# A change to a kernel

A Trainium2 kernel in raw Bass. Each change is traced through the code before it is run; then its result is given, and at the end why.

## The inputs

From the reference program:

~~~python
D_MODEL = 2048
BATCH = 1
SEQ = 256
DEPTH = 1
RMS_EPS = 1e-6
ATTN_HEADS = 16
ATTN_HEAD_DIM = 128
Q_LORA = 512
KV_LORA = 256
IDX_HEADS = 16
IDX_DIM = 64
INDEX_TOPK = 256
Q_BLOCK = 128
SSM_EXPAND = 2
SSM_INNER = SSM_EXPAND * D_MODEL
SSM_HEAD_DIM = 64
SSM_HEADS = SSM_INNER // SSM_HEAD_DIM
SSM_GROUPS = 8
SSM_HEADS_PER_GROUP = SSM_HEADS // SSM_GROUPS
SSM_STATE = 128
SSM_CONV = 4
SSM_CONV_DIM = SSM_INNER + 2 * SSM_GROUPS * SSM_STATE
SSM_CHUNK = 256
PEER_HEADS = 8
PEER_NKEYS = 128
PEER_EXPERTS = PEER_NKEYS * PEER_NKEYS
PEER_KEY_DIM = 128
PEER_TOPK = 16
PEER_BLOCK = 128
IN_WIDTHS = (Q_LORA, KV_LORA, IDX_DIM, IDX_HEADS, SSM_INNER, SSM_CONV_DIM, SSM_HEADS, D_MODEL, D_MODEL)
IN_WIDTH = sum(IN_WIDTHS)
IN_OFFSETS = tuple(int(o) for o in np.cumsum(IN_WIDTHS)[:-1])
kernel_name = "hybrid_dsa_mamba2_peer_block"
_drawn_inputs = setup_inputs
def setup_inputs(seed: int = 0) -> dict:
    key = jax.random.key(seed)
    ks = jax.random.split(key, 26)
    L = DEPTH
    f32 = jnp.float32
    def nrm(k, shape, fan_in):
        return jax.random.normal(k, shape, f32) * (fan_in ** -0.5)
    def gain(k, n):
        return 1.0 + 0.02 * jax.random.normal(k, (L, n), f32)
    dt0 = jnp.exp(jax.random.uniform(ks[13], (L, SSM_HEADS), f32, minval=float(np.log(1e-3)), maxval=float(np.log(1e-1))))
    return {
        "x": jax.random.normal(ks[0], (BATCH, SEQ, D_MODEL), f32),
        "g_norm1": gain(ks[1], D_MODEL),
        "w_in": nrm(ks[2], (L, D_MODEL, IN_WIDTH), D_MODEL),
        "g_cq": gain(ks[3], Q_LORA),
        "g_ckv": gain(ks[4], KV_LORA),
        "w_uq": nrm(ks[5], (L, Q_LORA, ATTN_HEADS * ATTN_HEAD_DIM), Q_LORA),
        "w_ukv": nrm(ks[6], (L, KV_LORA, ATTN_HEADS * 2 * ATTN_HEAD_DIM), KV_LORA),
        "g_qn": gain(ks[7], ATTN_HEAD_DIM),
        "g_kn": gain(ks[8], ATTN_HEAD_DIM),
        "w_iq": nrm(ks[9], (L, Q_LORA, IDX_HEADS * IDX_DIM), Q_LORA),
        "w_o_attn": nrm(ks[10], (L, ATTN_HEADS * ATTN_HEAD_DIM, D_MODEL), ATTN_HEADS * ATTN_HEAD_DIM),
        "conv_w": nrm(ks[11], (L, SSM_CONV, SSM_CONV_DIM), SSM_CONV),
        "conv_b": 0.02 * jax.random.normal(ks[12], (L, SSM_CONV_DIM), f32),
        "dt_bias": dt0 + jnp.log(-jnp.expm1(-dt0)),
        "a_log": jnp.log(jax.random.uniform(ks[14], (L, SSM_HEADS), f32, minval=1.0, maxval=16.0)),
        "d_skip": 1.0 + 0.1 * jax.random.normal(ks[15], (L, SSM_HEADS), f32),
        "g_ssm": gain(ks[16], SSM_INNER),
        "w_o_ssm": nrm(ks[17], (L, SSM_INNER, D_MODEL), SSM_INNER),
        "w_out": nrm(ks[18], (L, D_MODEL, D_MODEL), D_MODEL),
        "g_norm2": gain(ks[19], D_MODEL),
        "w_peer_q": nrm(ks[20], (L, D_MODEL, PEER_HEADS * 2 * PEER_KEY_DIM), D_MODEL),
        "peer_keys": nrm(ks[21], (L, PEER_HEADS, 2, PEER_NKEYS, PEER_KEY_DIM), PEER_KEY_DIM),
        "peer_u": nrm(ks[22], (L, PEER_EXPERTS, D_MODEL), D_MODEL),
        "peer_v": nrm(ks[23], (L, PEER_EXPERTS, D_MODEL), PEER_HEADS),
    }
def setup_inputs(seed=0):
    import zlib
    import numpy as np
    out = dict(_drawn_inputs(seed))
    spreads = {}
    factors = {'g_cq': 3.142,
     'g_ckv': 5.605,
     'g_qn': 6.281,
     'g_kn': 7.519,
     'g_ssm': 16.726,
     'conv_b': 3.958,
     'g_norm2': 7.468}
    for name, (base, spread) in spreads.items():
        noise = np.random.default_rng([zlib.crc32(name.encode()), seed]).standard_normal(out[name].shape)
        drawn = base * np.exp(spread * noise) if base else spread * noise
        out[name] = __import__('jax').numpy.asarray(drawn.astype(out[name].dtype))
    for name, factor in factors.items():
        out[name] = (out[name] * factor).astype(out[name].dtype)
    return out
~~~

## The kernel

This version passes the check below. Parts that the changes do not touch are left out, as marked.

~~~python
from contextlib import ExitStack
import concourse.bass as bass
from concourse import mybir
ALU = mybir.AluOpType
ACT = mybir.ActivationFunctionType
AX = mybir.AxisListType
F32 = mybir.dt.float32
F32R = mybir.dt.float32r
I32 = mybir.dt.int32
BF16 = mybir.dt.bfloat16
U32 = mybir.dt.uint32
P = 128
BANK = 512
PIECE_KC = 2
RING = 4
AHEAD = RING - 1
U_RING = 4
# ... lines 18 to 23 stand in the diff
HOT = 8
HOT_RING = 4
CHUNK = 16
NEG = -1.0e30
FAR = 3.0e38
TAKEN = -3.4e38
EPS = 1e-6
RSQRT_MAGIC = float(0x5F3759DF)
class Steps:
    def __init__(self, eng, sem):
        self.eng, self.sem, self.n, self.offset = eng, sem, 0, 0
    def mark(self, instruction):
        instruction.then_inc(self.sem, 1)
        self.n += 1
        return self.n
    def wait(self, n=None):
        self.eng.wait_ge(self.sem, self.offset + (self.n if n is None else n))
    def wait_apart(self, passed):
        self.wait()
        self.eng.sem_inc(passed, 1)
# ... lines 44 to 50 left out
def hybrid_block(nc, x, g_norm1, w_in, g_cq, g_ckv, w_uq, w_ukv, g_qn, g_kn, w_iq, w_o_attn,
                 conv_w, conv_b, dt_bias, a_log, d_skip, g_ssm, w_o_ssm, w_out,
                 g_norm2, w_peer_q, peer_keys, peer_u, peer_v, out):
    T, D = x.shape[1], x.shape[2]
    NT = T // P
# ... lines 56 to 62 left out
    SH = dt_bias.shape[1]
    INNER = g_ssm.shape[1]
    SG = 8
# ... lines 66 to 72 left out
    NK = peer_keys.shape[3]
    PK = 16
# ... lines 75 to 84 left out
    KP = KC // PIECE_KC
# ... lines 86 to 104 left out
    top = [(nc.sbuf_base + 63) // 64 * 64]
    most = [0]
    def sb(name, shape, dtype=F32):
        size = 4
        for s in shape[1:]:
            size *= s
        t = nc.alloc_sbuf_tensor_at(name, shape, dtype, offset=top[0])
        top[0] += (size + 31) // 32 * 32
        most[0] = max(most[0], top[0])
        return t
    ident = sb("ident", [P, P])
    r_ident_end = top[0]
# ... lines 117 to 119 left out
    ones = sb("ones", [P, P])
    r_consts = top[0]
# ... lines 122 to 134 left out
    r_act = top[0]
# ... lines 136 to 170 left out
    top[0] = r_qi
# ... lines 172 to 174 left out
    top[0] = r_attn_end
# ... lines 176 to 178 left out
    top[0] = r_after_bc
    x_sb = sb("x_sb", [P, NT, D])
    x_junk = sb("x_junk", [P, D])
    rows = sb("rows", [P, 3, P])
    cqn = sb("cqn", [P, NT, QL])
    assert top[0] <= r_after_attn
    top[0] = r_attn_end
    ckvn = sb("ckvn", [P, NT, KVL])
    kidx2 = sb("kidx2", [P, NT, 2, IDXD])
    sp = sb("sp", [P, 8, NT * SH])
    x_junk2 = sb("x_junk2", [P, D])
    qi_lo = sb("qi_lo", [P, IDXH * IDXD // P, T], F32R)
    top[0] = r_after_bc
# ... lines 192 to 212 left out
    UNITS = NT * PH
    top[0] = r_after_y
# ... lines 215 to 217 left out
    top[0] = r_keys
# ... lines 219 to 221 left out
    top[0] = r_bc
# ... lines 223 to 226 left out
    top[0] = r_after_bc
# ... lines 228 to 230 left out
    sc_first = sb("sc_first", [P, 2 * PH, NK])
    top_v = sb("top_v", [P, 2, 2, PK])
    top_i = sb("top_i", [P, 2, 2, PK], U32)
    top_f = sb("top_f", [P, 2, 2, PK])
    pair_i = sb("pair_i", [P, 2, PK], U32)
    pair_hl = sb("pair_hl", [P, 2, 2, PK], U32)
    pair_f = sb("pair_f", [P, 2, 2, PK])
    block_ident = sb("block_ident", [P, GROUP])
    part = sb("part", [P, 2, 2, PK])
# ... lines 240 to 243 left out
    eid = sb("eid", [P, UNITS, PK], U32)
    gate = sb("gate", [P, UNITS, PK])
# ... lines 246 to 248 left out
    gm_s = sb("gm_s", [P, 2, PK // 4, 4])
    gate_m = sb("gate_m", [P, UNITS, PK])
    iota_k = sb("iota_k", [P, NK])
# ... lines 252 to 258 stand in the diff
    top[0] = r_after_y
    dense_head = sb("dense_head", [P, DENSE_HEAD, T])
    assert top[0] <= r_keys
    top[0] = r_sc_first
    dense_tail = sb("dense_tail", [P, DENSE_TAIL, T])
    assert top[0] <= r_sc_first + 2 * PH * NK * 4
    top[0] = r_act + (U_RING + V_RING) * 4 * D
    dense_last = sb("dense_last", [P, DENSE - DENSE_HEAD - DENSE_TAIL, T])
    assert top[0] <= r_after_bc
# ... lines 268 to 272 left out
    top[0] = r_after_bc
    h2_t = sb("h2_t", [P, KC, T])
    r_dense = top[0]
    dense_raw = sb("dense_raw", [P, 2, D])
    top[0] = r_after_bc
    x1_back = sb("x1_back", [P, NT, D])
    top[0] = r_dense
    hot = sb("hot", [P, HOT_RING, HOT, NK])
    top[0] = r_keys + NT * D * 4
    r_keys_t = top[0]
    u_t = sb("u_t", [P, 2, TURN * P])
    dot_junk = sb("dot_junk", [P, D], BF16)
    top[0] = r_keys
    hot_gate = sb("hot_gate", [P, 2, CHUNK, DENSE])
    top[0] = r_late
    pick_hl = sb("pick_hl", [P, 2, UNITS * PK], U32)
    pick_hlf = sb("pick_hlf", [P, 2, UNITS * PK])
    pick_t = sb("pick_t", [P, 6, P])
    assert top[0] <= r_late + 2 * PH * NK * 4
    top[0] = r_late
    assert r_dense + HOT_RING * HOT * NK * 4 <= r_sc_first
# ... lines 294 to 305 stand in the diff
    assert r_v == r_act + 2 * KC * T * 4 and 2 * D * 4 == RING * PIECE_KC * BANK * 4
    assert U_RING * D * 4 <= 2 * KC * T * 4
    assert top[0] <= r_after_bc and most[0] <= nc.sbuf_usable_end, most[0]
    with ExitStack() as ctx:
        def sem(name):
            return ctx.enter_context(nc.semaphore(name))
# ... lines 312 to 314 left out
        pair_d = ctx.enter_context(nc.psum_tensor("pair_d", [P, 2, BANK], F32))
# ... lines 316 to 322 left out
        small_free_act = sem("small_free_act")
# ... lines 324 to 331 left out
        dve_passed = sem("dve_passed")
# ... lines 333 to 380 left out
        u_landed = [sem(f"u_landed{i}") for i in range(U_RING)]
# ... lines 382 to 389 left out
        merged = sem("merged")
        summed = sem("summed")
        stored = sem("stored")
        spilled = sem("spilled")
# ... lines 394 to 399 stand in the diff
        ut_copied = sem("ut_copied")
        ut_used = sem("ut_used")
        d_taken = sem("d_taken")
# ... lines 403 to 422 left out
        G_U, G_ACT, G_DVE = 4, 2, 2
        sf_act_g, sf_dve_g = sf_act_j + J * J_ACT, sf_dve_j + J * J_DVE
        U_late = U_ssm + SG * G_U
        sf_act_l, sf_dve_l = sf_act_g + SG * G_ACT, sf_dve_g + SG * G_DVE
# ... lines 427 to 435 left out
        BC0_AT = (4, 9, 14)
        POOL_SPLITS = KP + 3
        FIRST_TOP = KP
# ... lines 439 to 444 stand in the diff
        def last_top(u):
            return top_units(u) and top_units(u)[-1] == UNITS - 1
        V_IN_U = PK * (UNITS - 1)
        FIRST_V_AT = (PK - 3, PK - 1)
        V_PAIRS = V_IN_U - 4
        def v_ring(n):
            return n if n < V_IN_U else n - U_RING
        def v_groups(n):
            return n // 4 + 1 if n < V_PAIRS else V_PAIRS // 4 + (n - V_PAIRS) // 2 + 1
        def v_freed(r):
            return v_groups(r if r < V_IN_U else r + U_RING)
        def v_slot(n):
            if V_IN_U <= n < V_IN_U + U_RING:
                return u_slots[:, n - V_IN_U, :]
            return v_slots[:, v_ring(n) % V_RING, :]
        def v_landing(n):
            if V_IN_U <= n < V_IN_U + U_RING:
                return u_landed[n - V_IN_U], (PK * UNITS // U_RING + 1) * 16
            return v_landed[v_ring(n) % V_RING], (v_ring(n) // V_RING + 1) * 16
        U_TURNS = D // (TURN * P)
        CHUNKS = T // CHUNK
        HOTS = CHUNK // HOT
# ... lines 467 to 515 left out
        def _(sp):
            for t in range(NT):
                sp.dma_start(x_sb[:, t, :], x[0, t * P:(t + 1) * P, :]).then_inc(x_landed[t], 16)
            def piece(n, local, w, row0, col0, width=BANK):
# ... lines 520 to 522 left out
                src = w[0, bass.ds(row0, PIECE_KC * P), bass.ds(col0, width)]
                sp.dma_start(w_raw[:, slot, :, 0:width],
                             src.rearrange("(k p) n -> p k n", p=P)).then_inc(raw_landed[slot], 16)
# ... lines 526 to 528 left out
            def gate_block(n, local, g):
                for j in range(KP):
# ... lines 531 to 533 left out
                    for b in range(2):
                        src = w_in[0, j * PIECE_KC * P:(j + 1) * PIECE_KC * P,
                                   bass.ds(g * half + (c_gate + b * D), half)]
                        sp.dma_start(w_raw[:, slot, :, b * half:(b + 1) * half],
                                     src.rearrange("(k p) n -> p k n", p=P)).then_inc(raw_landed[slot], 16)
            full_block(n_first, 0, w_in, c_cq, QL)
            for j in range(KP):
                n = n_first + KP + j
                piece(n, n, w_in, j * PIECE_KC * P, c_ckv, IN2 - SH)
                src = w_in[0, j * PIECE_KC * P:(j + 1) * PIECE_KC * P, c_dt:c_dt + SH]
                sp.dma_start(w_raw[:, n % RING, :, IN2 - SH:IN2],
                             src.rearrange("(k p) n -> p k n", p=P)).then_inc(raw_landed[n % RING], 16)
            for i, v in enumerate((dt_bias, a_log, d_skip)):
                sp.dma_start(steps_bc[:, i, :], v[0:1, :].broadcast_to([P, SH])).then_inc(steps_landed, 16)
# ... lines 548 to 562 left out
            for i, (b, k) in enumerate(YA_ORDER):
# ... lines 564 to 575 left out
            for i in range(4 * KP):
                piece(n_pq + i, i, w_peer_q, i % KP * PIECE_KC * P, i // KP * BANK)
                if i == RING + 2:
                    sp.wait_ge(acc_free_dve, af_dve_l + 4)
# ... lines 580 to 587 stand in the diff
                    sp.wait_ge(ut_full, U_TURNS * (i - 1))
                dense_block(peer_u, i)
            sp.wait_ge(ut_used, U_TURNS * DENSE)
            sp.wait_ge(spilled, 16 * NT)
# ... lines 592 to 594 left out
            for i in range(DENSE):
# ... lines 596 to 600 left out
            for c in range(4):
                cols = slice(c * BANK, (c + 1) * BANK)
# ... lines 603 to 606 left out
        def _(pool):
            steps = Steps(pool, pool_step)
            def select(t, pattern, base, channel, fill):
                steps.wait()
# ... lines 611 to 619 left out
            steps.wait()
# ... lines 621 to 630 left out
            steps.wait()
# ... lines 632 to 637 left out
            for n in range(n_bc0, n_bc0 + POOL_SPLITS):
                slot = n % RING
                pool.wait_ge(hi_split, n + 1)
                pool.tensor_tensor(w_lo[:, slot, :, :], w_raw[:, slot, :, :], w_hi[:, slot, :, :].bitcast(F32),
                                   ALU.subtract).then_inc(lo_split, 1)
            with pool.Fori(0, J - 1) as j:
                pool.wait_ge(acc_free_dve, j * J_AD + af_dve_j)
                pool.tensor_copy(conv_g[:, :, :], taps[:, :, bass.ds(j * 4 + (XC + 4), 4)]).then_inc(conv_g_ready, 1)
# ... lines 646 to 649 left out
            steps.wait()
# ... lines 651 to 655 left out
            with pool.Fori(0, SG) as g:
                pool.wait_ge(small_free_dve, g * G_DVE + sf_dve_g)
                pool.dma_start(cum_row[:, :, :].rearrange("p h t -> p (h t)"),
                               cum_dram[bass.ds(g, 1), :].broadcast_to([P, GH * T])).then_inc(cum_landed, 16)
                pool.tensor_copy(conv_g[:, :, :], taps[:, :, bass.ds(g * 4, 4)]).then_inc(group_ready, 1)
                pool.tensor_copy(bc_g[:, :, :], bc_pairs[:, :, bass.ds(g, 1), :].rearrange("p k g t -> p k (g t)")).then_inc(group_ready, 1)
                pool.tensor_copy(per_head_g[:, :, :], per_head[:, :, bass.ds(g * GH, GH)]).then_inc(group_ready, 1)
                pool.tensor_copy(gain_g[:, :], columns[:, bass.ds(g * 4 + (5 * CC + KC), 4)]).then_inc(group_ready, 1)
                pool.wait_ge(group_ready, g * 4 + 4)
                pool.wait_ge(small_free_act, g * G_ACT + (sf_act_g + G_ACT))
                for t in range(NT):
                    pool.tensor_tensor(y_skip[:, t, :].rearrange("p (h c) -> p h c", c=SHD),
                                       x_tok[:, t, :].rearrange("p (h c) -> p h c", c=SHD),
                                       per_head_g[:, 4, :].unsqueeze(2).broadcast_to([P, GH, SHD]),
                                       ALU.mult).then_inc(skip_ready, 1)
                pool.wait_ge(acc_free_act, g * 2 + (af_act_g + 2))
                ya_cols = ya[:, :, bass.ds(g * (BANK // 2), BANK // 2)]
                pool.tensor_tensor(ya_cols, ya_cols, gate_a[:, :, :], ALU.mult).then_inc(gated_a, 1)
            pool.wait_ge(gated_a, SG)
            for d in range(4):
                cols = slice(d * BANK, (d + 1) * BANK)
                pool.wait_ge(acc_free_dve, af_dve_l - 4 + d + 1)
                steps.mark(pool.tensor_tensor(yb[:, :, cols], yb[:, :, cols], gate_b[:, :, cols], ALU.mult))
                steps.wait()
                pool.tensor_tensor(ya[:, :, cols], ya[:, :, cols], yb[:, :, cols], ALU.add).then_inc(mixed, 1)
# ... lines 681 to 685 left out
            pool.dma_start(gain2[:, :], g_norm2[0:1, :].broadcast_to([P, D])).then_inc(late_landed[2], 16)
            def gather_u(u, k):
                n = PK * u + k
                if n >= U_RING:
                    pool.wait_ge(u_free, n - U_RING + 1)
# ... lines 691 to 697 stand in the diff
                    pool.wait_ge(lo_split, n_all - 2 * (1 - n))
                elif n < 6:
                    pool.wait_ge(w_used, n_all - 2 * (1 - n % 2))
# ... lines 701 to 703 left out
                if V_IN_U <= n < V_IN_U + U_RING:
                    pool.wait_ge(u_free, PK * UNITS - U_RING + n - V_IN_U + 1)
                    pool.sem_inc(pool_passed, 1)
                elif n >= V_RING:
                    pool.wait_ge(v_free, v_freed(v_ring(n) - V_RING))
# ... lines 709 to 715 stand in the diff
            steps.wait()
            pool.sem_inc(pool_passed, 1)
            pool.tensor_copy(iota_k[:, :], iota_ki[:, :]).then_inc(iota_ready, 1)
# ... lines 719 to 745 left out
        def _(act):
# ... lines 747 to 764 left out
            def vec(i, row, v):
                n = v.shape[0]
                act.dma_start(rows[row:row + n, i, :], v).then_inc(rows_landed, 16)
# ... lines 768 to 829 left out
            for h in range(IDXH):
# ... lines 831 to 833 left out
                act.activation(relu[:, h % 2].rearrange("p t s -> p (t s)"), small[:, (U_idx + h) % 2, :],
                               ACT.Relu).then_inc(small_free_act, 1)
# ... lines 836 to 854 left out
            def trip(j, last=False):
# ... lines 856 to 876 left out
                for k, (dst, gain) in enumerate(((q_t, q_gain), (q_t, q_gain), (k_t, k_gain), (k_t, k_gain))):
# ... lines 878 to 881 left out
                    act.activation(dst[:, 2 * (k % 2):2 * (k % 2) + 2, :].rearrange("p h t -> p (h t)"),
                                   small[:, k % 2, :], ACT.Copy, scale=gain).then_inc(small_free_act, 1)
# ... lines 884 to 912 left out
            act.activation(cum_heads[:, :], pair_d[0:SH, 0, 0:T], ACT.Copy, scale=-1.0).then_inc(cum_copied, 1)
# ... lines 914 to 918 left out
            with act.Fori(0, SG) as g:
# ... lines 920 to 946 left out
                for t in range(NT):
                    full(use(t))
                    act.activation(x_tok[:, t, :], small[:, t, :], ACT.Copy).then_inc(small_free_act, 1)
# ... lines 950 to 973 left out
            for n in range(4 * KP):
# ... lines 975 to 978 left out
                if b == 1 and k < 2:
                    for r in (2 * k, 2 * k + 1):
                        full(U_late + 8 + r)
                        act.activation(keys_t[:, 4 * r:4 * r + 4, :].rearrange("p c k -> p (c k)"),
                                       small[:, r % 2, :], ACT.Copy).then_inc(small_free_act, 1)
# ... lines 984 to 994 left out
            def spread_part(units, q):
                per = 16 * len(units) // 4
                for n in range(per * q, per * (q + 1)):
                    u = units[n // 16]
                    if n == 0:
                        act.wait_ge(unit_ids, units[-1] + 1)
# ... lines 1001 to 1003 left out
            def query_scores(b):
                for t in range(NT):
                    full(U_late + 20 + NT * b + t)
                    act.activation(sc[t][:, 4 * b:4 * b + 4, :].rearrange("p c k -> p (c k)"),
                                   small[:, t, :], ACT.Copy, scale=rstd[:, t:t + 1]).then_inc(small_free_act, 1)
# ... lines 1009 to 1051 left out
            def dense_block(b):
# ... lines 1053 to 1059 left out
                act.activation(dense_a(b, slice(0, T)), pair_d[:, 0, b % 2 * T:(b % 2 + 1) * T], ACT.Gelu).then_inc(d_taken, 1)
# ... lines 1061 to 1069 left out
            def hot_of(j):
# ... lines 1071 to 1081 left out
                act.activation(hot[:, j % HOT_RING, :, :], hot[:, j % HOT_RING, :, :], ACT.Relu, scale=-1.0,
                               bias=iota_k[:, 1:2]).then_inc(hot_ready, 1)
# ... lines 1084 to 1112 left out
        def _(dve):
            steps = Steps(dve, dve_step)
            def split(at):
# ... lines 1116 to 1118 left out
                dve.tensor_tensor(w_lo[:, slot, :, 0:w], w_raw[:, slot, :, 0:w], w_hi[:, slot, :, 0:w].bitcast(F32),
                                  ALU.subtract).then_inc(lo_split, 1)
# ... lines 1121 to 1123 left out
            def step(instruction):
                steps.mark(instruction)
                steps.wait()
# ... lines 1127 to 1136 left out
            def conv_taps(acc_sb, ps, biased, first=None):
                dve.wait_ge(conv_biased, biased)
                for back in range(1, TAPS):
# ... lines 1140 to 1148 left out
                    if back < TAPS - 1:
                        steps.wait()
# ... lines 1151 to 1165 left out
            dve.sem_inc(x_rstd, 1)
# ... lines 1167 to 1176 left out
            for n in range(2 * KP + 1):
# ... lines 1178 to 1189 left out
                if n == 2 * KP - 1:
# ... lines 1191 to 1203 left out
                    steps.wait()
# ... lines 1205 to 1207 left out
            for b in range(2):
                dve.wait_ge(acc_free_act, b + 1)
                blocks = slice(4 * b, 4 * b + 4)
                dve.tensor_tensor(qi_lo[:, blocks, :].rearrange("p c t -> p (c t)"),
                                  (A, pair_d)[b][:, :, :].rearrange("p b n -> p (b n)"),
                                  qi_hi[:, blocks, :].bitcast(F32).rearrange("p c t -> p (c t)"),
                                  ALU.subtract).then_inc(qi_split, 1)
                if b == 0:
                    dve.wait_ge(small_full, U_first + 4)
                    step(dve.tensor_copy(ki_hi[:, :], small[:, (U_first + 3) % 2, 0:T]))
                    dve.tensor_tensor(ki_lo[:, :], small[:, (U_first + 3) % 2, 0:T], ki_hi[:, :].bitcast(F32),
                                      ALU.subtract).then_inc(small_free_dve, 1)
# ... lines 1220 to 1243 left out
            for h in range(IDXH):
                dve.wait_ge(small_free_act, h + 1)
# ... lines 1246 to 1257 left out
            dve.tensor_tensor(da_split[:, 2:4, :], sp[:, 6, :].rearrange("p (t h) -> p t h", t=NT),
                              da_split[:, 0:2, :].bitcast(F32), ALU.subtract).then_inc(da_lo, 1)
# ... lines 1260 to 1278 left out
            def trip(j, last=False):
# ... lines 1280 to 1286 left out
                dve.tensor_reduce(ss[:, 0:8], sq[:, :, :], AX.X, ALU.add).then_inc(sq_used, 1)
# ... lines 1288 to 1290 left out
                dve.tensor_reduce(ss[:, 8:16], sq[:, :, :], AX.X, ALU.add).then_inc(sq_used, 1)
# ... lines 1292 to 1301 left out
                steps.wait()
# ... lines 1303 to 1305 left out
                for pair in range(2):
                    for h in (2 * pair, 2 * pair + 1):
# ... lines 1308 to 1316 left out
                        steps.wait()
# ... lines 1318 to 1332 left out
                for r in range(2):
                    dve.wait_ge(turned_hi, j * 2 + (T_j + r + 1))
                    heads = bass.ds(j * 4 + 2 * r, 2)
                    dve.tensor_tensor(attn_lo[:, heads, :], A[:, r, :].rearrange("p (h t) -> p h t", h=2),
                                      attn_hi[:, heads, :].bitcast(F32), ALU.subtract).then_inc(acc_free_dve, 1)
# ... lines 1338 to 1348 left out
            with dve.Fori(0, SG) as g:
# ... lines 1350 to 1352 left out
                def delays(first, n):
                    for i in range(first, first + n):
                        dve.scalar_tensor_tensor(mix_t[:, i, 0:2 * P], cum_row[:, i, :], per_head_g[:, 0, i:i + 1],
                                                 past[:, 0:2 * P], ALU.add, ALU.min)
                        dve.scalar_tensor_tensor(mix_t[:, i, 2 * P:3 * P], cum_row[:, i, P:2 * P],
                                                 per_head_g[:, 1, i:i + 1], past[:, 2 * P:3 * P],
                                                 ALU.add, ALU.min).then_inc(delayed, 1)
# ... lines 1360 to 1377 left out
                for t in range(NT):
                    dve.wait_ge(small_free_act, g * G_ACT + (sf_act_g + t + 1))
# ... lines 1380 to 1387 left out
                for t in range(NT):
                    dve.wait_ge(skip_ready, g * NT + (t + 1))
                    dve.tensor_tensor(y_skip[:, t, :], y_skip[:, t, :], pair_d[:, t, :], ALU.add).then_inc(y_taken, 1)
# ... lines 1391 to 1407 left out
                for d in range(4):
# ... lines 1409 to 1411 left out
                    ps = (A, B, A, pair_d)[d]
                    dve.tensor_tensor(yb[:, :, d * BANK:(d + 1) * BANK], yb[:, :, d * BANK:(d + 1) * BANK],
                                      ps[:, :, :], ALU.add).then_inc(acc_free_dve, 1)
# ... lines 1415 to 1421 left out
            for n in range(4 * KP):
# ... lines 1423 to 1428 left out
                if k == KP - 1:
                    done(dve, At(n_wout + n))
                    if b == 0:
                        dve.wait_ge(late_landed[0], 16 * NT)
# ... lines 1433 to 1438 stand in the diff
                all_units = slice(units[0], units[0] + n)
                def wait():
                    steps.wait_apart(dve_passed)
                def best16(k, vals, idxs, tables):
                    e = slice(8 * k, 8 * k + 8)
                    for v, tb in zip(vals, tables):
                        steps.mark(dve.max(v[:, e], tb))
                    wait()
                    for v, ix, tb in zip(vals, idxs, tables):
                        steps.mark(dve.max_index(ix[:, e], v[:, e], tb))
                        if k == 0:
                            steps.mark(dve.match_replace(tb, v[:, e], tb, TAKEN))
                keys_of = [(u, c) for u in range(n) for c in range(2)]
                dve.wait_ge(small_free_act, sf_act_l + 4 + NT * ((h + n - 1) // 2) + t + 1)
                for k in range(2):
                    best16(k, [top_v[:, u, c, :] for u, c in keys_of], [top_i[:, u, c, :] for u, c in keys_of],
# ... lines 1455 to 1460 stand in the diff
                                             top_v[:, 0:n, 1, :].unsqueeze(2).broadcast_to([P, n, PK, PK]), ALU.add))
                wait()
                for k in range(2):
                    best16(k, [pair_v[:, u % 8, :] for u in units], [pair_i[:, u, :] for u in range(n)],
                           [cand[:, u, :, :].rearrange("p i j -> p (i j)") for u in range(n)])
                    between()
                    wait()
                dve.tensor_scalar(g_max[:, all_units], pair_v[:, now, 0], -1.0, None, ALU.mult).then_inc(top_ready, n)
                steps.mark(dve.tensor_scalar(pair_hl[:, 0:n, 0, :], pair_i[:, 0:n, :], 4, None, ALU.logical_shift_right))
                steps.mark(dve.tensor_scalar(pair_hl[:, 0:n, 1, :], pair_i[:, 0:n, :], PK - 1, None, ALU.bitwise_and))
                wait()
                steps.mark(dve.tensor_copy(pair_f[:, 0:n, :, :], pair_hl[:, 0:n, :, :]))
                between()
                wait()
                for u in range(n):
                    steps.mark(dve.tensor_tensor((cand, pick)[u][:, :, :, :],
                                                 pair_f[:, u, :, :].unsqueeze(3).broadcast_to([P, 2, PK, PK]),
                                                 iota16[:, :].unsqueeze(1).unsqueeze(1).broadcast_to([P, 2, PK, PK]),
                                                 ALU.is_equal))
                wait()
                for u in range(n):
                    steps.mark(dve.tensor_tensor((cand, pick)[u][:, :, :, :], (cand, pick)[u][:, :, :, :],
                                                 top_f[:, u, :, :].unsqueeze(2).broadcast_to([P, 2, PK, PK]), ALU.mult))
                wait()
                for u in range(n):
                    for c in range(2):
# ... lines 1487 to 1493 stand in the diff
                    i = PK * u + k
                    dve.wait_ge(u_landed[i % U_RING], (i // U_RING + 1) * 16)
                    slot = u_slots[:, i % U_RING, :]
                    if i == PK:
                        dve.wait_ge(small_free_act, sf_act_l + 4 + 4 * NT)
                    if i >= PK:
                        dve.wait_ge(u_free, i)
                    dve.tensor_tensor_reduce(dot_junk[:, :] if i >= PK else slot, slot, h2[:, u // PH, :], 1.0, 0.0,
                                             ALU.mult, ALU.add, dots[:, u % 2, k:k + 1]).then_inc(u_free, 1)
                    after_dot(i)
            def scale_gates(units):
                n = slice(units[0], units[-1] + 1)
                dve.wait_ge(gate_exp, units[-1] + 1)
                dve.wait_ge(unit_ids, units[-1] + 1)
# ... lines 1508 to 1514 stand in the diff
                dve.tensor_tensor(share_s[:, u % 2, :, :], gelu_s[:, u % 2, :, :], gm_s[:, u % 2, :, :],
                                  ALU.mult).then_inc(shared, 1)
                if u >= 2:
                    dve.wait_ge(v_free, 4 * (u - 1))
                dve.wait_ge(shared, u + 1)
                dve.tensor_tensor(weight[:, u % 2, :, :, :].rearrange("p q g i -> p (q g) i"),
                                  block_ident[:, :].unsqueeze(1).broadcast_to([P, PK, GROUP]),
                                  share_s[:, u % 2, :, :].rearrange("p q g -> p (q g)").unsqueeze(2)
                                  .broadcast_to([P, PK, GROUP]), ALU.mult).then_inc(weighed, 1)
# ... lines 1524 to 1527 left out
            def add_first():
                for i, ps in enumerate((A, B)):
                    cols = x1_back[:, 0, i * 2 * BANK:(i + 1) * 2 * BANK]
                    dve.tensor_tensor(cols, cols, ps[:, :, :].rearrange("p b n -> p (b n)"),
                                      ALU.add).then_inc(merged, 1)
            def merge_dense():
                dve.wait_ge(dense_used, DENSE)
                dve.wait_ge(merged, 2)
# ... lines 1536 to 1544 stand in the diff
                now = slice(CHUNK * k % P, CHUNK * k % P + CHUNK)
                t = CHUNK * k // P
                hg = hot_gate[:, k % 2, :, :]
                if k == 0:
                    dve.wait_ge(picks_back, 2)
# ... lines 1550 to 1556 stand in the diff
                t, first = HOT * j // P, HOT * j % P
                if j < HOT_RING:
                    dve.wait_ge(ut_full, U_TURNS * DENSE)
                if j >= HOT_RING:
                    dve.wait_ge(hot_used, j - HOT_RING + 1)
                dve.tensor_tensor(hot[:, j % HOT_RING, :, :],
                                  pick_t[:, 2 + t, first:first + HOT].unsqueeze(2).broadcast_to([P, HOT, NK]),
                                  iota_n[:, :].unsqueeze(1).broadcast_to([P, HOT, NK]),
                                  ALU.is_equal).then_inc(hot_made, 1)
            def weigh_dense(c):
                if c == 0:
                    dve.wait_ge(d_taken, DENSE)
                dve.wait_ge(hot_used, HOTS * (c + 1))
                tokens = slice(CHUNK * c, CHUNK * (c + 1))
                gates = gate_bank(c)[:, 0:CHUNK * DENSE].rearrange("p (t b) -> p b t", b=DENSE)
# ... lines 1572 to 1588 left out
            def merge_last():
                for c in range(4):
                    dve.wait_ge(summed, c + 1)
                    cols = x1_back[:, 1, c * BANK:(c + 1) * BANK]
                    dve.tensor_tensor(cols, cols, (small, pair_d)[c // 2][:, c % 2, :], ALU.add).then_inc(merged, 1)
# ... lines 1594 to 1598 left out
            for n in range(FIRST_TOP + 1):
# ... lines 1600 to 1602 left out
                if n == 2:
                    dve.wait_ge(x1_squared, 4 * NT)
                    step(dve.tensor_reduce(ss[:, 0:NT], ss[:, 8:16].rearrange("p (t d) -> p t d", d=4), AX.X, ALU.add))
                    rsqrt(NT, D)
                    dve.sem_inc(rstd2_ready, 1)
                    dve.wait_ge(late_landed[2], 16)
                    dve.wait_ge(small_free_act, sf_act_l + 4)
                    dve.wait_ge(acc_free_dve, af_dve_l + 4)
                if 3 <= n < 3 + NT:
# ... lines 1612 to 1617 stand in the diff
            dve.wait_ge(h2_ready, NT)
            dotted = [0]
            def ticked_dot():
                some_dots(0, dotted[0], 1)
# ... lines 1622 to 1661 left out
        def _(pe):
# ... lines 1663 to 1701 left out
            transpose_to(small[:, 0, 4 * CC:COLS], rows[0:n_vec, 2, :], n_vec).then_inc(small_full, 1)
# ... lines 1703 to 1735 left out
            for h in range(IDXH):
# ... lines 1737 to 1739 left out
                if h >= 2:
                    pe.wait_ge(small_free_act, h - 1)
# ... lines 1742 to 1751 left out
            pe.wait_ge(small_free_act, IDXH)
# ... lines 1753 to 1762 left out
            def trip(j, last=False):
                def at(k):
                    return At(n_attn + (J - 1) * J_P + k) if last else At(n_attn + k, j, J_P)
                def act_free(n):
                    pe.wait_ge(small_free_act, j * J_ACT + (sf_act_j + n))
# ... lines 1768 to 1857 left out
            with pe.Fori(0, SG) as g:
                def at(k):
                    return At(n_ssm + k, g, G_P)
                def act_free(n):
                    pe.wait_ge(small_free_act, g * G_ACT + (sf_act_g + n))
# ... lines 1863 to 1908 left out
            def turn_keys(r):
                if r >= 2:
                    pe.wait_ge(small_free_act, sf_act_l + r - 1)
# ... lines 1912 to 1922 left out
            for n in range(4 * KP):
# ... lines 1924 to 1936 left out
                if b and k in X1_AT:
                    if n == KP + X1_AT[0]:
                        pe.wait_ge(small_free_act, sf_act_l + 4)
                    turn_x1(2 * (b - 1) + X1_AT.index(k))
            def key_scores(b):
                pe.wait_ge(acc_free_act, af_act_l + b + 1)
                for t in range(NT):
                    if b:
                        pe.wait_ge(small_free_act, sf_act_l + 4 + NT * (b - 1) + t + 1)
                    for c in range(4):
                        ins = pe.matmul(small[:, t, c * NK:(c + 1) * NK], qp[:, b % 2, c, t * P:(t + 1) * P],
                                        keys_t[:, 4 * b + c, :], start=True, stop=True)
                    ins.then_inc(small_full, 1)
            for n in range(4 * KP):
# ... lines 1951 to 1959 left out
                    pe.wait_ge(acc_free_act, af_act_l + b - 1)
                piece(At(n_pq + n), BANK, (A, B)[b % 2], q_act_hi, q_act_lo, PIECE_KC * k, k == 0, k == KP - 1, True)
                if n < 2:
# ... lines 1963 to 1968 stand in the diff
                    pe.wait_ge(h2_copied, r - 1)
                for i in range(2):
                    for t in range(NT):
# ... lines 1972 to 1974 left out
            def dense_dots(b):
                def turn_u(c):
# ... lines 1977 to 1979 left out
                    for i in range(TURN):
                        first = (TURN * c + i) * P
                        ins = transpose_to(small[:, n % 2, i * P:(i + 1) * P], dense_raw[:, b % 2, first:first + P])
                    ins.then_inc(ut_full, 1)
                pe.wait_ge(dense_landed[b % 2], (b // 2 + 1) * 16)
# ... lines 1985 to 2009 left out
            def dense_gates(c):
                if c == 0:
                    pe.wait_ge(d_taken, DENSE)
# ... lines 2013 to 2029 left out
            def dense_sums(i, t):
                if t == 0:
                    if i == 0:
                        pe.wait_ge(a_ready, len(dense_parts) * CHUNKS)
                    pe.wait_ge(dense_landed[i % 2], (DENSE // 2 + i // 2 + 1) * 16)
# ... lines 2035 to 2057 left out
            pe.wait_ge(small_free_act, sf_act_l + 4 + 4 * NT)
            for u in range(UNITS):
# ... lines 2060 to 2063 left out
                for q in range(4):
                    n = PK * u + 4 * q
                    together = 4 if n < V_PAIRS else 2
                    for first in range(0, 4, together):
                        group = range(first, first + together)
                        for g in group:
                            pe.wait_ge(*v_landing(n + g))
# ... lines 2071 to 2103 left out
~~~

## The check

Each version is built for the chip and then run in the instruction-level simulator with its race detector on. The run must end, and the outputs must be finite and agree with the reference within bounds. A version can fail by a data race, a semaphore race, a deadlock, NaN or inf, wrong values, a read of memory that it has not written, or a refusal by the build. The simulator fills memory that was never written with NaN and refuses most reads of bytes that still belong to an earlier tile. The race detector takes semaphore waits and drains, with what follows from them, as order. Queue order serves between TensorE's matmuls and transposes, except in the row-tile case below; on another engine it does not order a compute instruction's write after an earlier compute instruction's read, whatever the distance. It also counts as data races, when nothing orders them, two engines on one PSUM bank and 32-partition quadrant, reads included; two matmuls from different row tiles of one tiling mode into one bank and quadrant; and two Pool instructions in which different Q7 cores both read or both write the same 16 partitions, the cores being counted from each operand's start partition. A wait on an engine's compute instruction covers its earlier compute instructions. Most reads of SBUF or PSUM bytes last written under another tensor's name are refused, padding included.

## Change 1, to the kernel above

~~~diff
--- before.py
+++ after.py
@@ -18,6 +18,8 @@
 V_RING = 7
 GROUP = 32
 DENSE = 32
+SIDE = 1
+FAVOR_HEADS = 2
 DENSE_HEAD = 16
 DENSE_TAIL = 8
 TURN = 4
@@ -252,7 +254,7 @@
     iota_ki = sb("iota_ki", [P, NK], I32)
     iota_n = sb("iota_n", [P, NK])
     assert top[0] <= r_after_y
-    FIRST_DENSE = (NK - DENSE) * NK
+    EXPERTS = NK * NK
     PICKS = PH * PK
     x1_dram = nc.dram_tensor("x1_dram", (T, D), F32, kind="Internal").ap()
     assert NT * PICKS == UNITS * PK
@@ -294,12 +296,24 @@
     sc = [sc_first, sb("sc_last", [P, 2 * PH, NK])]
     v_eid = sb("v_eid", [P, UNITS, PK // 4, 4], U32)
     weight = sb("weight", [P, 2, PK // 4, 4, GROUP])
+    favor_i = sb("favor_i", [P, DENSE], U32)
+    favor_f = sb("favor_f", [P, DENSE])
+    favor_s = sb("favor_s", [P, 8])
     top[0] = r_ident_end
     cand = sb("cand", [P, 2, PK, PK])
     pick = sb("pick", [P, 2, PK, PK])
     assert top[0] <= r_consts
+    top[0] = r_ident_end
+    hits = sb("hits", [P, 2 * PK, DENSE])
+    assert top[0] <= r_consts
     top[0] = r_act
     u_slots = sb("u_slots", [P, U_RING, D])
+    top[0] = r_act
+    favor_e = sb("favor_e", [P, NT * FAVOR_HEADS, NK])
+    favor_8 = sb("favor_8", [P, NT * FAVOR_HEADS, 8])
+    favor_p = sb("favor_p", [P, NK])
+    assert top[0] <= r_act + D * 4
+    top[0] = r_act + U_RING * D * 4
     r_v = top[0]
     v_slots = sb("v_slots", [P, V_RING, D])
     assert (r_conv - r_v) % (4 * D) == 0
@@ -394,6 +408,9 @@
         x1_landed = sem("x1_landed")
         dense_landed = [sem(f"dense_landed{i}") for i in range(2)]
         iota_ready = sem("iota_ready")
+        favor_ready = sem("favor_ready")
+        favor_full = sem("favor_full")
+        favored = sem("favored")
         h2_turned = sem("h2_turned")
         h2_copied = sem("h2_copied")
         ut_full = sem("ut_full")
@@ -439,6 +456,7 @@
         TOP_TICKS = 6
         X1_AT = (4, 5)
         SCORES_AT = 0
+        FAVOR_AT = KP + 3
         LEAD = PK + 3
         def top_units(u):
             return range(2 * u, 2 * u + 2) if u < 8 else range(0)
@@ -580,8 +598,11 @@
                     for t in range(NT):
                         sp.dma_start(x1_dram[t * P:(t + 1) * P, :], x1[:, t, :]).then_inc(spilled, 16)
             def dense_block(table, i):
-                rows = slice(FIRST_DENSE + i * NK, FIRST_DENSE + (i + 1) * NK)
-                sp.dma_start(dense_raw[:, i % 2, :], table[0, rows, :]).then_inc(dense_landed[i % 2], 16)
+                key = sp.value_load(favor_i[0:1, i:i + 1], min_val=0, max_val=NK - 1)
+                by_key = table[0].rearrange("(a b) d -> a b d", b=NK)
+                src = by_key[:, bass.ds(key, 1), :] if SIDE else by_key[bass.ds(key, 1), :, :]
+                sp.dma_start(dense_raw[:, i % 2, :], src.rearrange("a b d -> (a b) d")).then_inc(dense_landed[i % 2], 16)
+            sp.wait_ge(favored, 1)
             sp.wait_ge(w_used, n_all)
             for i in range(DENSE):
                 if i >= 2:
@@ -691,7 +712,7 @@
                     pool.sem_inc(pool_passed, 1)
                 pool.indirect_dma_start(u_slots[:, n % U_RING, :], None, peer_u[0],
                                         bass.IndirectOffsetOnAxis(ap=eid[:, u, k:k + 1], axis=0),
-                                        bounds_check=FIRST_DENSE - 1, oob_is_err=False).then_inc(u_landed[n % U_RING], 16)
+                                        bounds_check=EXPERTS - 1, oob_is_err=False).then_inc(u_landed[n % U_RING], 16)
             def gather_v(n):
                 u, m = n // PK, n % PK
                 if n < 2:
@@ -709,7 +730,7 @@
                     pool.sem_inc(pool_passed, 1)
                 pool.indirect_dma_start(v_slot(n), None, peer_v[0],
                                         bass.IndirectOffsetOnAxis(ap=v_eid[:, u, m // 4, m % 4:m % 4 + 1], axis=0),
-                                        bounds_check=FIRST_DENSE - 1, oob_is_err=False).then_inc(v_landing(n)[0], 16)
+                                        bounds_check=EXPERTS - 1, oob_is_err=False).then_inc(v_landing(n)[0], 16)
             pool.wait_ge(w_used, n_pq)
             steps.mark(pool.memset(v_slots[:, (r_conv - r_v) // (4 * D), 0:(r_bc - r_conv) // 4], 0.0))
             steps.mark(pool.iota(iota_ki[:, :], pattern=[[1, NK]], base=0, channel_multiplier=0))
@@ -1433,6 +1454,24 @@
                     cols = slice(b * BANK, (b + 1) * BANK)
                     dve.tensor_tensor(x1[:, :, cols], x1[:, :, cols], (A, B)[b % 2][:, :, :],
                                       ALU.add).then_inc(acc_free_dve, 1)
+            def favor_scores():
+                dve.wait_ge(small_free_act, sf_act_l + 4 + NT)
+                tables = [sc[t][:, 2 * h + SIDE, :] for t in range(NT) for h in range(FAVOR_HEADS)]
+                for n, tb in enumerate(tables):
+                    steps.mark(dve.max(favor_8[:, n, :], tb))
+                steps.wait_apart(dve_passed)
+                for n, tb in enumerate(tables):
+                    dve.tensor_scalar(favor_e[:, n, :], tb, favor_8[:, n, 7:8], 0.0, ALU.subtract,
+                                      ALU.max).then_inc(favor_ready, 1)
+            def favor_keys():
+                dve.wait_ge(favor_full, 1)
+                step(dve.tensor_copy(favor_p[:, :], pair_d[:, 0, 0:NK]))
+                for k in range(0, DENSE, 8):
+                    step(dve.max(favor_s[:, :], favor_p[:, :]))
+                    steps.mark(dve.max_index(favor_i[:, k:k + 8], favor_s[:, :], favor_p[:, :]))
+                    step(dve.match_replace(favor_p[:, :], favor_s[:, :], favor_p[:, :], TAKEN))
+                step(dve.tensor_copy(favor_f[:, :], favor_i[:, :]))
+                dve.sem_inc(favored, 1)
             def top_experts(units, between):
                 t, h, n = units[0] // PH, units[0] % PH, len(units)
                 now = slice(units[0] % 8, units[0] % 8 + n)
@@ -1455,6 +1494,8 @@
                            [sc[t][:, 2 * (h + u) + c, :] for u, c in keys_of])
                     between()
                     wait()
+                if units[0] == 0:
+                    favor_keys()
                 steps.mark(dve.tensor_copy(top_f[:, 0:n, :, :], top_i[:, 0:n, :, :]))
                 steps.mark(dve.tensor_tensor(cand[:, 0:n, :, :],
                                              top_v[:, 0:n, 0, :].unsqueeze(3).broadcast_to([P, n, PK, PK]),
@@ -1487,7 +1528,17 @@
                         steps.mark(dve.tensor_reduce(part[:, c, u, :], (cand, pick)[u][:, c, :, :], AX.X, ALU.add))
                 between()
                 wait()
-                dve.scalar_tensor_tensor(eid[:, all_units, :], part[:, 0, 0:n, :], float(NK), part[:, 1, 0:n, :],
+                hit = hits[:, 0:n * PK, :]
+                side = part[:, SIDE, 0:n, :].rearrange("p u k -> p (u k)")
+                other = part[:, 1 - SIDE, 0:n, :].rearrange("p u k -> p (u k)")
+                steps.mark(dve.tensor_tensor(hit, side.unsqueeze(2).broadcast_to([P, n * PK, DENSE]),
+                                             favor_f[:, :].unsqueeze(1).broadcast_to([P, n * PK, DENSE]), ALU.is_equal))
+                wait()
+                steps.mark(dve.scalar_tensor_tensor(side, other, float(NK), side, ALU.mult, ALU.add))
+                wait()
+                steps.mark(dve.tensor_reduce(other, hit, AX.X, ALU.add))
+                wait()
+                dve.scalar_tensor_tensor(eid[:, all_units, :].rearrange("p u k -> p (u k)"), other, float(EXPERTS), side,
                                          ALU.mult, ALU.add).then_inc(unit_ids, n)
             def some_dots(u, first, n):
                 for k in range(first, first + n):
@@ -1508,7 +1559,7 @@
                 step(dve.reciprocal(g_inv[:, n], g_sum[:, n]))
                 step(dve.tensor_tensor(gate[:, n, :], gate[:, n, :],
                                        g_inv[:, n].unsqueeze(2).broadcast_to([P, len(units), PK]), ALU.mult))
-                dve.scalar_tensor_tensor(gate_m[:, n, :], eid[:, n, :], float(FIRST_DENSE), gate[:, n, :],
+                dve.scalar_tensor_tensor(gate_m[:, n, :], eid[:, n, :], float(EXPERTS), gate[:, n, :],
                                          ALU.is_lt, ALU.mult).then_inc(scaled, len(units))
             def weights_of(u):
                 dve.wait_ge(gelued, u + 1)
@@ -1536,9 +1587,9 @@
                 add_first()
             def picks_of():
                 ids = eid[:, :, :].rearrange("p u k -> p (u k)")
-                steps.mark(dve.tensor_scalar(pick_hl[:, 0, :], ids, 7, None, ALU.logical_shift_right))
-                step(dve.tensor_scalar(pick_hl[:, 1, :], ids, NK - 1, None, ALU.bitwise_and))
-                steps.mark(dve.tensor_scalar(pick_hlf[:, 0, :], pick_hl[:, 0, :], -float(NK - DENSE), None, ALU.add))
+                steps.mark(dve.tensor_scalar(pick_hl[:, SIDE, :], ids, 7, NK - 1, ALU.logical_shift_right, ALU.bitwise_and))
+                step(dve.tensor_scalar(pick_hl[:, 1 - SIDE, :], ids, NK - 1, None, ALU.bitwise_and))
+                steps.mark(dve.tensor_copy(pick_hlf[:, 0, :], pick_hl[:, 0, :]))
                 step(dve.tensor_scalar(pick_hlf[:, 1, :], pick_hl[:, 1, :], -1.0, None, ALU.mult))
                 dve.sem_inc(picks_ready, 1)
             def gates_of(k):
@@ -1550,7 +1601,7 @@
                 if k >= 2:
                     dve.wait_ge(hot_used, HOTS * (k - 1))
                 step(dve.tensor_tensor(hg, pick_t[:, t, now].unsqueeze(2).broadcast_to([P, CHUNK, DENSE]),
-                                       iota_k[:, 0:DENSE].unsqueeze(1).broadcast_to([P, CHUNK, DENSE]), ALU.is_equal))
+                                       favor_f[:, :].unsqueeze(1).broadcast_to([P, CHUNK, DENSE]), ALU.is_equal))
                 dve.tensor_tensor(hg, hg, pick_t[:, 4 + t, now].unsqueeze(2).broadcast_to([P, CHUNK, DENSE]),
                                   ALU.mult).then_inc(hot_gated, 1)
             def last_hot_of(j):
@@ -1612,6 +1663,7 @@
                     t = n - 3
                     dve.scalar_tensor_tensor(h2[:, t, :], x1[:, t, :], rstd[:, t:t + 1], gain2[:, :],
                                              ALU.mult, ALU.mult).then_inc(h2_ready, 1)
+            favor_scores()
             top_experts([0], next_tick)
             for k in range(3):
                 next_tick()
@@ -1963,6 +2015,12 @@
                     turn_x1(6 + n)
                 if k == SCORES_AT and b:
                     key_scores(b - 1)
+                if n == FAVOR_AT:
+                    pe.wait_ge(favor_ready, NT * FAVOR_HEADS)
+                    for i in range(NT * FAVOR_HEADS):
+                        ins = pe.matmul(pair_d[:, 0, 0:NK], ones[:, :], favor_e[:, i, :], start=i == 0,
+                                        stop=i == NT * FAVOR_HEADS - 1)
+                    ins.then_inc(favor_full, 1)
             key_scores(3)
             def turn_h2(r):
                 if r >= 2:
~~~

### Trace

1. Hunks in order.
- Constants: `SIDE = 1`, `FAVOR_HEADS = 2`.
- `FIRST_DENSE` becomes `EXPERTS = NK * NK` = 16384.
- New SBUF: `favor_i`, `favor_f`, `favor_s` after `weight`; `hits` over `cand` and `pick`; `favor_e`, `favor_8`, `favor_p` at `r_act`, over `u_slots` slot 0.
- Semaphores `favor_ready`, `favor_full`, `favored`; `FAVOR_AT` = 8 + 3 = 11.
- SP: `dense_block` loads a key from `favor_i`, after `favored`.
- Pool: both gathers take `bounds_check=EXPERTS - 1`.
- DVE: `favor_scores`, `favor_keys`, a hit term in `eid`, a new threshold in `gate_m`, new `picks_of`, `favor_f` in `gates_of`.
- PE: four matmuls into `pair_d[:, 0, 0:NK]` at n = 11.

2. Space. `hits` is 32·32·4 = 4096 bytes; `cand` is 2·16·16·4 = 2048 and `pick` 2048, so the end is the same. `favor_e` is 4·128·4 = 2048 bytes, `favor_8` 4·8·4 = 128 and `favor_p` 512: 2688 of the 8192 bytes that the assert allows. The three small tensors add 128 + 128 + 32 bytes. `r_v` returns to `r_act + U_RING*D*4` through the new line, so `v_slots` does not move.

3. Are the scores present in `favor_scores`? It waits `sf_act_l + 4 + NT`, which is both t copies of `query_scores(0)`. Those write columns 0..7. The tables are `2*h + SIDE` = 1 and 3 for t = 0, 1, all written. The four maxima write `favor_8`, and `wait_apart` follows before `favor_8[:, n, 7:8]` is read as a scalar. Each `favor_e` write increments `favor_ready`, to 4, and PE waits for 4.

4. PSUM. PE writes `pair_d` bank 0 and the last matmul increments `favor_full`; DVE waits 1 and copies. `ones` is [128,128], so every partition gets the sum over 128 tokens, and four accumulating matmuls with `start` only at i = 0 cover both t and both heads. Could dense work overwrite bank 0 too early? `dense_dots` waits `dense_landed`, whose DMA stands after `sp.wait_ge(favored, 1)`, which DVE raises after its copy. Closed.

5. Can PE reach n = 11? DVE runs `for n in range(FIRST_TOP + 1)`, n = 0..8, then `top_experts([0], next_tick)`. Before `favor_keys` there are two `between()` calls. If each tick splits exactly piece n, pieces 0..10 are split, piece 11 is not, and `favor_full` would need a split that DVE performs only after its own wait. That would be a deadlock. If the splits run ahead by one or more (an `AHEAD = RING - 1` exists), it is not one. The body of `next_tick` and the lines in the n loop that split are left out, so this stays a possible fault, not a shown one.

6. Key selection. Rounds k = 0, 8, 16, 24: `max`, waited; `max_index` into `favor_i[:, k:k+8]`; `match_replace` with `TAKEN`, and the `step` covers both. After four rounds exactly 32 entries of `favor_p` hold -3.4e38 in every partition. `favor_f` is copied, waited, then `favored` rises. SP's load from `favor_i[0:1, i:i+1]` therefore reads finished data, bounded by 127.

7. `eid` for n = 1. `hit` reads `side` and `favor_f`, waited; `side` becomes other·128 + side. With SIDE = 1, `other` is part[0], the high key, so the id is right. `other` then takes the hit count, 0 or 1, and eid = hit·16384 + id, at most 32767 and exact in fp32. `hits` overwrites `cand` and `pick` after the waited reductions, and its last read is waited before `unit_ids`. Sound.

8. `picks_of`. `pick_hl[:, 1]` is (id >> 7) & 127, dropping the hit bit; `pick_hl[:, 0]` is id & 127, the favoured side. `gates_of` compares it with `favor_f`. The SP source for SIDE = 1 is `by_key[:, key, :]`, 128 rows ordered by the high key, matching the hot index -pick_hl[1]. Values agree.

9. Order of the first gather against the favor buffers. `gather_u(0, 0)` takes its index from `eid`, complete at `unit_ids`, which follows `favor_keys` on DVE. There `favor_full` covers PE's reads of `favor_e`, and the steps cover `favor_p`. No race shows here. What last read `r_act` before `favor_e` is in left-out lines, though `acc_free_dve` at `af_dve_l + 4` was waited, so the w_out products are finished.

10. What does slot 0 hold where the gather skips a row? A favoured pick has eid ≥ 16384, above `EXPERTS - 1`, and `oob_is_err=False` leaves that partition's slot bytes as they were. The printed Pool code shows that leftovers matter: it memsets just the stretch of one `v_slots` slot from `r_conv` to `r_bc` before gathers begin. The old leftovers in u slot 0 were earlier data of the region; no printed memset touches `u_slots`. Now the last writer is the favor code: `favor_p` lies at bytes 2176..2687 of slot 0, elements 544..671, with 32 values of -3.4e38.

11. Follow i = 0. `some_dots(0, 0, 1)` runs `tensor_tensor_reduce(slot, slot, h2[:, 0, :], ...)` over all 2048 columns. `h2` is normalised x1 times `g_norm2`, drawn near 1 and multiplied by 7.468, so most |h2| exceed 1. The fp32 maximum is about 3.4028e38; -3.4e38 times anything beyond about 1.001 is infinite. Thirty-two such columns with mixed signs of h2 give +inf and -inf, and the sum is NaN.

12. Does a row skip at pick 0? 32 of 128 keys are favoured, chosen by the excess of heads 0 and 1, and unit 0 is head 0 of tokens 0..127. At least a quarter of those tokens are expected to have a favoured top pick.

13. Does the zero gate protect it? `gate_m` is (eid < 16384)·gate = 0, but `share_s` is `gelu_s` times `gm_s`, and 0 times NaN is NaN. `weight` spreads it, also against the zeros of `block_ident`, and the PE sums carry it to other tokens of the group. Moreover the infinite products are written into the slot itself, since i < PK, and a skip at i = 4 meets them again. A left-out clear of slot 0 between `favor_keys` and the gather would stop this, but none is printed.

14. Would the ownership rule refuse the read first? The passing kernel also left earlier names' bytes in skipped rows of slots, with a quarter of the experts skipped, so the gather seems to count as the slot's write; the value then decides.

15. Weighing. The `TAKEN` leftovers under skipped rows of `u_slots` slot 0 follow from printed lines and hit many tokens. The tick count before `favor_full` could stop the kernel earlier as a deadlock, but rests on left-out lines. The forecast is infinities and NaN from the first dot of unit 0, with the deadlock second.

Verdict before the run: it produces NaN or inf (chance of passing: 22 in 100).

### Result

The version produced NaN or inf.

~~~text
NonfiniteError: u_slots_178 has 1448 nonfinite elements, 0.5523681640625%
~~~

## Trying a fix

Steps 10, 11 and 13 found it: `TAKEN` times `h2` overflows in slot 0's skipped rows. The fraction makes `u_slots_178` one 128 by 2048 slot; its 1448 elements need at least 46 rows of 32 such columns. The counts are nonnegative, so -1.0 can mark taken keys.

~~~diff
--- before.py
+++ after.py
@@ -1470,5 +1470,5 @@
                     step(dve.max(favor_s[:, :], favor_p[:, :]))
                     steps.mark(dve.max_index(favor_i[:, k:k + 8], favor_s[:, :], favor_p[:, :]))
-                    step(dve.match_replace(favor_p[:, :], favor_s[:, :], favor_p[:, :], TAKEN))
+                    step(dve.match_replace(favor_p[:, :], favor_s[:, :], favor_p[:, :], -1.0))
                 step(dve.tensor_copy(favor_f[:, :], favor_i[:, :]))
                 dve.sem_inc(favored, 1)
~~~

Each `favor_e` is clamped at 0, so -1.0 stays below every remaining sum and the same 32 keys are chosen. Skipped rows then hold small finite values; four products with `h2` stay finite, and `gate_m` zeroes their share. No space, count or wait changes. The reached dot shows that `favor_keys` does not deadlock. What remains is a later fault in the dense path or a race that this stop hid. Chance of passing: 82 in 100.

The patched version passed the check.

The pass confirms that the value left in `favor_p` caused the stop. The patched version was not run on a chip. The patch cures the overflow, adds no wait and gives up no part of the change; skipped rows still hold stale bytes, now finite. "The counts are nonnegative" names the wrong thing: `favor_p` holds sums of score excesses clamped at 0. They are nonnegative, so -1.0 serves.

## Why change 1 failed

The rule that decides the case is that a row skipped by the gather keeps its old bytes, and that the dot then reads them as data. It rests on the meaning of `bounds_check` with `oob_is_err=False`, and the patch bears it out, since it alters only a value left in `favor_p`.

Before the change the kernel passed, so the stale bytes that slot 0 then held did no such harm; what wrote them stands in left-out lines. The overflow is plain fp32 arithmetic, so a chip would likely be harmed too (not run).

The trace in hindsight. The forecast was right, by the real cause: steps 10 and 11 decided it.

Step 3 is false in "Those write columns 0..7": `query_scores(0)` writes `4 * b:4 * b + 4`, which is 0 to 3; the tables 1 and 3 are still covered.

Step 5 rested on the left-out body of `next_tick`; the run reached the dots and the patched version passed with the same waits, so that deadlock does not exist. Step 12 guessed how often pick 0 is skipped. Step 14 guessed that the ownership rule would stay silent, and the result bears that out. The NaN sum of step 11 and the spread in step 13 were not shown by this run, whose message names the slot alone.

To carry over. When a scratch buffer is laid over a slot whose gather may skip rows, check the last values left in it: a sentinel near the fp32 maximum overflows in a multiply by a factor only slightly above 1, even where a zero gate is meant to drop the row.
